# Rescheduling of the attention front end: first-layer input transposes, bank plan of the pool columns, key factors, pool outputs and first scores

A Trainium2 kernel in raw Bass, reviewed for correctness before it was run.

## The reference

~~~python
import jax
import jax.numpy as jnp
from jax import lax
import numpy as np
D_MODEL = 1024
BATCH = 1
SEQ = 256
DEPTH = 2
DEC_BATCH = 8
DEC_SEQ = 4
PAST_LEN = 2048
PAGE_SIZE = 128
POOL_WINDOWS = (2, 4, 8, 16)
N_POOL_GROUPS = len(POOL_WINDOWS)
POOL_GROUP = D_MODEL // 8
POOL_W = N_POOL_GROUPS * POOL_GROUP
POOL_STATE = max(POOL_WINDOWS) - 1
ATT_GROUPS = ((128, 1), (512, 4), (2048, 16))
N_ATT_GROUPS = len(ATT_GROUPS)
HEAD_DIM = 64
HEADS_PER_GROUP = D_MODEL // 128
N_ATT_HEADS = N_ATT_GROUPS * HEADS_PER_GROUP
GROUP_W = HEADS_PER_GROUP * HEAD_DIM
QKV_W = N_ATT_GROUPS * GROUP_W
ATT_OUT_W = GROUP_W
N_BRANCH = 2
IN_COLS = POOL_W + 3 * QKV_W + N_BRANCH * D_MODEL
Q_BLOCK = 128
ALIBI_MAX = 8.0
D_FF = ((8 * D_MODEL // 3 + 255) // 256) * 256
N_EXPERTS = 8
TOP_K = 2
D_FF_EXPERT = 7 * D_MODEL // 2
MOE_BLOCK_ROWS = 512
N_DENSE = (DEPTH + 1) // 2
N_MOE = DEPTH // 2
RMS_EPS = 1e-6
NEG_INF = -1e30
kernel_name = 'hybrid_pool_dilated_attn_decoder_step'
def rmsnorm(x, g):
    xf = x.astype(jnp.float32)
    y = xf * lax.rsqrt(jnp.mean(xf * xf, axis=-1, keepdims=True) + RMS_EPS)
    return (y * g.astype(jnp.float32)).astype(x.dtype)
def alibi_slopes():
    i = np.arange(1, N_ATT_HEADS + 1, dtype=np.float32)
    s = np.exp2(-ALIBI_MAX * i / N_ATT_HEADS).astype(np.float32)
    return jnp.asarray(s.reshape(N_ATT_GROUPS, HEADS_PER_GROUP))
def project(xn, w_in, q_gain, k_gain):
    b, l, _ = xn.shape
    z = xn @ w_in
    hs = (b, l, N_ATT_GROUPS, HEADS_PER_GROUP, HEAD_DIM)
    o = POOL_W
    u = z[..., :o]
    q = rmsnorm(z[..., o:o + QKV_W].reshape(hs), q_gain)
    k = rmsnorm(z[..., o + QKV_W:o + 2 * QKV_W].reshape(hs), k_gain)
    v = z[..., o + 2 * QKV_W:o + 3 * QKV_W].reshape(hs)
    gates = z[..., o + 3 * QKV_W:].reshape(b, l, N_BRANCH, D_MODEL)
    return u, q, k, v, gates
def causal_pool(u, pos):
    b, l, _ = u.shape
    uf = u.astype(jnp.float32)
    cp = jnp.concatenate([jnp.zeros((b, 1, POOL_W), jnp.float32), jnp.cumsum(uf, axis=1)], axis=1)
    means = []
    for gi, win in enumerate(POOL_WINDOWS):
        c = cp[..., gi * POOL_GROUP:(gi + 1) * POOL_GROUP]
        lagged = jnp.concatenate([jnp.zeros((b, win - 1, POOL_GROUP), jnp.float32), c[:, :l - win + 1]], axis=1)
        cnt = jnp.minimum(pos + 1, win).astype(jnp.float32)
        means.append((c[:, 1:] - lagged) / cnt[None, :, None])
    return jnp.concatenate(means, axis=-1) - uf
def pool_branch(u, pos, w_pool, pool_scale):
    b, l, _ = u.shape
    m = causal_pool(u, pos).reshape(b, l, N_POOL_GROUPS, POOL_GROUP)
    y = jnp.einsum('blgc,gcd->blgd', m, w_pool.astype(jnp.float32)).reshape(b, l, POOL_W)
    return (y * pool_scale.astype(jnp.float32)).astype(u.dtype)
def band_attention_prompt(q, k, v, dil, band, slopes):
    b, s, h, dh = q.shape
    l = s // dil
    nb = -(-l // Q_BLOCK)
    lp = nb * Q_BLOCK
    bb = b * dil
    def strided(t):
        return t.reshape(b, l, dil, h, dh).transpose(0, 2, 1, 3, 4).reshape(bb, l, h, dh).astype(jnp.float32)
    qs = jnp.pad(strided(q), ((0, 0), (0, lp - l), (0, 0), (0, 0))).reshape(bb, nb, Q_BLOCK, h, dh)
    def key_blocks(t):
        tp = jnp.pad(strided(t), ((0, 0), (Q_BLOCK, lp - l), (0, 0), (0, 0))).reshape(bb, nb + 1, Q_BLOCK, h, dh)
        return jnp.concatenate([tp[:, :-1], tp[:, 1:]], axis=2)
    kb, vb = key_blocks(k), key_blocks(v)
    qi = jnp.arange(Q_BLOCK)[:, None]
    kj = jnp.arange(2 * Q_BLOCK)[None, :]
    dist = qi - kj + Q_BLOCK
    key_idx = jnp.arange(nb)[:, None, None] * Q_BLOCK - Q_BLOCK + kj[None]
    valid = (dist >= 0) & (dist <= band) & (key_idx >= 0)
    sc = jnp.einsum('bnqhd,bnkhd->bnhqk', qs, kb) * (HEAD_DIM ** -0.5)
    sc = sc - slopes.astype(jnp.float32)[:, None, None] * (dist * dil).astype(jnp.float32)
    sc = jnp.where(valid[None, :, None], sc, NEG_INF)
    lse = jax.nn.logsumexp(sc, axis=-1)
    p = jnp.exp(sc - lse[..., None])
    o = jnp.einsum('bnhqk,bnkhd->bnqhd', p, vb).reshape(bb, lp, h, dh)[:, :l]
    o = o.reshape(b, dil, l, h, dh).transpose(0, 2, 1, 3, 4).reshape(b, s, h, dh)
    lse = lse.transpose(0, 1, 3, 2).reshape(bb, lp, h)[:, :l]
    lse = lse.reshape(b, dil, l, h).transpose(0, 2, 1, 3).reshape(b, s, h)
    return o, lse
def band_attention_sample(q, k_all, v_all, n_past, dil, band, slopes):
    t = q.shape[1]
    j = jnp.arange(band + 1)
    idx = n_past + jnp.arange(t)[:, None] - j[None, :] * dil
    valid = idx >= 0
    idx = jnp.maximum(idx, 0)
    kg = k_all[:, idx].astype(jnp.float32)
    vg = v_all[:, idx].astype(jnp.float32)
    sc = jnp.einsum('bthd,btjhd->bhtj', q.astype(jnp.float32), kg) * (HEAD_DIM ** -0.5)
    sc = sc - slopes.astype(jnp.float32)[:, None, None] * (j * dil).astype(jnp.float32)
    sc = jnp.where(valid, sc, NEG_INF)
    lse = jax.nn.logsumexp(sc, axis=-1)
    p = jnp.exp(sc - lse[..., None])
    o = jnp.einsum('bhtj,btjhd->bthd', p, vg)
    return o, lse.transpose(0, 2, 1)
def combine_groups(outs, lses):
    o = jnp.stack(outs, axis=0)
    w = jax.nn.softmax(jnp.stack(lses, axis=0), axis=0)
    y = jnp.sum(o * w[..., None], axis=0)
    return y.reshape(y.shape[0], y.shape[1], ATT_OUT_W)
def merge_branches(pool_o, att_o, gates, w_bp, w_ba, w_o):
    g = jax.nn.sigmoid(gates.astype(jnp.float32)).astype(pool_o.dtype)
    h = g[..., 0, :] * (pool_o @ w_bp) + g[..., 1, :] * (att_o @ w_ba)
    return h @ w_o
def swiglu_dense(x, w1, w3, w2):
    return (jax.nn.silu(x @ w1) * (x @ w3)) @ w2
def moe_rows_per_block(n_assign):
    r = 8
    while r < n_assign // N_EXPERTS and r < MOE_BLOCK_ROWS:
        r *= 2
    return r
def moe_swiglu(x, router_w, router_b, wg, wu, wd):
    shp = x.shape
    xf = x.reshape(-1, D_MODEL)
    n = xf.shape[0]
    logits = xf.astype(jnp.float32) @ router_w.astype(jnp.float32) + router_b.astype(jnp.float32)
    top_v, top_e = lax.top_k(logits, TOP_K)
    gate = jax.nn.softmax(top_v, axis=-1)
    a = n * TOP_K
    rows = moe_rows_per_block(a)
    n_blocks = -(-(a + N_EXPERTS * (rows - 1)) // rows)
    e_flat = top_e.reshape(-1)
    order = jnp.argsort(e_flat)
    e_sorted = e_flat[order]
    tok_sorted = (order // TOP_K).astype(jnp.int32)
    g_sorted = gate.reshape(-1)[order]
    counts = jnp.bincount(e_flat, length=N_EXPERTS)
    padded = (counts + rows - 1) // rows * rows
    start = jnp.cumsum(counts) - counts
    pend = jnp.cumsum(padded)
    pstart = pend - padded
    dest = pstart[e_sorted] + jnp.arange(a) - start[e_sorted]
    row_tok = jnp.full((n_blocks * rows,), n, dtype=jnp.int32).at[dest].set(tok_sorted)
    xb = jnp.concatenate([xf, jnp.zeros((1, D_MODEL), xf.dtype)], axis=0)[row_tok]
    xb = xb.reshape(n_blocks, rows, D_MODEL)
    blk_e = jnp.minimum(jnp.sum(jnp.arange(n_blocks)[:, None] * rows >= pend[None, :], axis=1), N_EXPERTS - 1)
    def expert_block(args):
        xblk, e = args
        return swiglu_dense(xblk, wg[e], wu[e], wd[e])
    yb = lax.map(expert_block, (xb, blk_e)).reshape(n_blocks * rows, D_MODEL)
    y = yb[dest] * g_sorted[:, None].astype(yb.dtype)
    out = jnp.zeros((n, D_MODEL), yb.dtype).at[tok_sorted].add(y)
    return out.reshape(shp)
def setup_inputs(seed: int = 0) -> dict:
    key = jax.random.key(seed)
    ks = jax.random.split(key, 32)
    f32 = jnp.float32
    def nrm(k, shape, scale):
        return jax.random.normal(k, shape, f32) * scale
    lw = [min(win, PAST_LEN) for win, _ in ATT_GROUPS]
    kvs = (HEADS_PER_GROUP, HEAD_DIM)
    return {
        'x_prompt': nrm(ks[0], (BATCH, SEQ, D_MODEL), 1.0),
        'x_sample': nrm(ks[1], (DEC_BATCH, DEC_SEQ, D_MODEL), 1.0),
        'state_pool': nrm(ks[2], (DEPTH, DEC_BATCH, POOL_STATE, POOL_W), 1.0),
        'cache_kv_g0': nrm(ks[3], (DEPTH, DEC_BATCH, lw[0], 2) + kvs, 1.0),
        'cache_kv_g1': nrm(ks[4], (DEPTH, DEC_BATCH, lw[1], 2) + kvs, 1.0),
        'cache_kv_g2': nrm(ks[5], (DEPTH, DEC_BATCH, lw[2], 2) + kvs, 1.0),
        'norm_attn': 1.0 + nrm(ks[6], (DEPTH, D_MODEL), 0.02),
        'w_in': nrm(ks[7], (DEPTH, D_MODEL, IN_COLS), D_MODEL ** -0.5),
        'q_norm': 1.0 + nrm(ks[8], (DEPTH, HEAD_DIM), 0.02),
        'k_norm': 1.0 + nrm(ks[9], (DEPTH, HEAD_DIM), 0.02),
        'w_pool': nrm(ks[10], (DEPTH, N_POOL_GROUPS, POOL_GROUP, POOL_GROUP), POOL_GROUP ** -0.5),
        'pool_scale': 1.0 + nrm(ks[11], (DEPTH, POOL_W), 0.02),
        'w_branch_pool': nrm(ks[12], (DEPTH, POOL_W, D_MODEL), POOL_W ** -0.5),
        'w_branch_attn': nrm(ks[13], (DEPTH, ATT_OUT_W, D_MODEL), ATT_OUT_W ** -0.5),
        'w_out': nrm(ks[14], (DEPTH, D_MODEL, D_MODEL), D_MODEL ** -0.5),
        'norm_ffn': 1.0 + nrm(ks[15], (DEPTH, D_MODEL), 0.02),
        'w1_dense': nrm(ks[16], (N_DENSE, D_MODEL, D_FF), D_MODEL ** -0.5),
        'w3_dense': nrm(ks[17], (N_DENSE, D_MODEL, D_FF), D_MODEL ** -0.5),
        'w2_dense': nrm(ks[18], (N_DENSE, D_FF, D_MODEL), D_FF ** -0.5),
        'router_w': nrm(ks[19], (N_MOE, D_MODEL, N_EXPERTS), D_MODEL ** -0.5),
        'router_b': nrm(ks[20], (N_MOE, N_EXPERTS), 0.01),
        'we_gate': nrm(ks[21], (N_MOE, N_EXPERTS, D_MODEL, D_FF_EXPERT), D_MODEL ** -0.5),
        'we_up': nrm(ks[22], (N_MOE, N_EXPERTS, D_MODEL, D_FF_EXPERT), D_MODEL ** -0.5),
        'we_down': nrm(ks[23], (N_MOE, N_EXPERTS, D_FF_EXPERT, D_MODEL), D_FF_EXPERT ** -0.5),
    }
def reference(x_prompt, x_sample, state_pool, cache_kv_g0, cache_kv_g1, cache_kv_g2,
              norm_attn, w_in, q_norm, k_norm, w_pool, pool_scale, w_branch_pool, w_branch_attn,
              w_out, norm_ffn, w1_dense, w3_dense, w2_dense, router_w, router_b,
              we_gate, we_up, we_down):
    slopes = alibi_slopes()
    caches = (cache_kv_g0, cache_kv_g1, cache_kv_g2)
    seq = x_prompt.shape[1]
    t_new = x_sample.shape[1]
    pos_p = jnp.arange(seq)
    pos_s = PAST_LEN - POOL_STATE + jnp.arange(POOL_STATE + t_new)
    xp, xs = x_prompt, x_sample
    pool_p, pool_s = [], []
    kv_p = [[] for _ in ATT_GROUPS]
    kv_s = [[] for _ in ATT_GROUPS]
    for layer in range(DEPTH):
        u, q, k, v, gates = project(rmsnorm(xp, norm_attn[layer]), w_in[layer], q_norm[layer], k_norm[layer])
        pool_o = pool_branch(u, pos_p, w_pool[layer], pool_scale[layer])
        outs, lses = [], []
        for gi, (win, dil) in enumerate(ATT_GROUPS):
            o, l = band_attention_prompt(q[:, :, gi], k[:, :, gi], v[:, :, gi], dil, win // dil, slopes[gi])
            outs.append(o)
            lses.append(l)
            keep = min(win, seq)
            kv_p[gi].append(jnp.stack([k[:, -keep:, gi], v[:, -keep:, gi]], axis=2))
        pool_p.append(u[:, -POOL_STATE:])
        att_o = combine_groups(outs, lses).astype(xp.dtype)
        xp = xp + merge_branches(pool_o, att_o, gates, w_branch_pool[layer], w_branch_attn[layer], w_out[layer])
        u, q, k, v, gates = project(rmsnorm(xs, norm_attn[layer]), w_in[layer], q_norm[layer], k_norm[layer])
        ext = jnp.concatenate([state_pool[layer].astype(u.dtype), u], axis=1)
        pool_o = pool_branch(ext, pos_s, w_pool[layer], pool_scale[layer])[:, POOL_STATE:]
        outs, lses = [], []
        for gi, (win, dil) in enumerate(ATT_GROUPS):
            c = caches[gi][layer].astype(k.dtype)
            n_past = c.shape[1]
            k_all = jnp.concatenate([c[:, :, 0], k[:, :, gi]], axis=1)
            v_all = jnp.concatenate([c[:, :, 1], v[:, :, gi]], axis=1)
            o, l = band_attention_sample(q[:, :, gi], k_all, v_all, n_past, dil, win // dil, slopes[gi])
            outs.append(o)
            lses.append(l)
            kv_s[gi].append(jnp.stack([k[:, :, gi], v[:, :, gi]], axis=2))
        pool_s.append(ext[:, -POOL_STATE:])
        att_o = combine_groups(outs, lses).astype(xs.dtype)
        xs = xs + merge_branches(pool_o, att_o, gates, w_branch_pool[layer], w_branch_attn[layer], w_out[layer])
        i = layer // 2
        if layer % 2 == 0:
            xp = xp + swiglu_dense(rmsnorm(xp, norm_ffn[layer]), w1_dense[i], w3_dense[i], w2_dense[i])
            xs = xs + swiglu_dense(rmsnorm(xs, norm_ffn[layer]), w1_dense[i], w3_dense[i], w2_dense[i])
        else:
            xp = xp + moe_swiglu(rmsnorm(xp, norm_ffn[layer]), router_w[i], router_b[i], we_gate[i], we_up[i], we_down[i])
            xs = xs + moe_swiglu(rmsnorm(xs, norm_ffn[layer]), router_w[i], router_b[i], we_gate[i], we_up[i], we_down[i])
    return (xp, xs,
            jnp.stack(pool_p), jnp.stack(pool_s),
            jnp.stack(kv_p[0]), jnp.stack(kv_s[0]),
            jnp.stack(kv_p[1]), jnp.stack(kv_s[1]),
            jnp.stack(kv_p[2]), jnp.stack(kv_s[2]))
_drawn_inputs = setup_inputs
def setup_inputs(seed=0):
    import zlib
    import numpy as np
    out = dict(_drawn_inputs(seed))
    spreads = {}
    factors = {'q_norm': 4.111, 'k_norm': 3.532, 'router_b': 2.983}
    for name, (base, spread) in spreads.items():
        noise = np.random.default_rng([zlib.crc32(name.encode()), seed]).standard_normal(out[name].shape)
        drawn = base * np.exp(spread * noise) if base else spread * noise
        out[name] = jnp.asarray(drawn.astype(out[name].dtype))
    for name, factor in factors.items():
        out[name] = (out[name] * factor).astype(out[name].dtype)
    return out
~~~

## The kernel before

This version passed the check below.

Parts that the change does not touch are left out, as marked.

~~~python
import numpy as np
from contextlib import ExitStack
import concourse.bass as bass
from concourse import mybir
from concourse.alu_op_type import AluOpType as ALU
F32 = mybir.dt.float32
I32 = mybir.dt.int32
U32 = mybir.dt.uint32
F32R = mybir.dt.float32r
ACT = mybir.ActivationFunctionType
AX = mybir.AxisListType
PART = 128
D = 1024
KT = D // PART
SEQ, DB, DS = 256, 8, 4
NS = DB * DS
T = SEQ + NS
LAYERS = 2
H, HD, G = 8, 64, 3
GW = H * HD
J = GW // PART
QKV = G * GW
HEADS = G * H
QUAD = 32
POOL_W = 512
PG = POOL_W // PART
IN_COLS = POOL_W + 3 * QKV + 2 * D
WINDOWS = (2, 4, 8, 16)
DIL = (1, 4, 16)
SPAN = (128, 512, 2048)
PAST = 2048
STATE = 15
FF = 2816
FT = FF // PART
NE, FE = 8, 3584
ET = FE // PART
EPS = 1e-6
MASKED = 1e33
NEG = -1e30
CH = 2048
RING = 5
SRING = 2
UNIT, UNITS_HELD = 512, 24
HB = 2
BH = DB // HB
ROWS = BH * DS * H
TT = ((0, 128), (128, 128), (256, 32))
SLOTS = 96
SB = SLOTS // QUAD
BLOCKS = 3
EW = (384, 512)
EA = (0, EW[0])
EXTRA = NE * (BLOCKS - 1)
ITEMS = NE + EXTRA
LOW, HIGH = 41216, 11984
SLOPES = np.exp2(-8.0 * np.arange(1, G * H + 1) / (G * H)).astype(np.float32).reshape(G, H)
def shape_constants():
# ... lines 58 to 62 left out
    for at, g, d in ((0, 0, 2 * p - keys), (SEQ, 0, 2 * p + 1 - keys), (2 * SEQ, 1, 2 * (p - f)), (2 * SEQ + PART, 2, 2 * (p - f))):
        ok = (d >= 0) & (d <= SPAN[g]) & (d % DIL[g] == 0)
        dist[:, at:at + d.shape[1]] = np.where(ok, d, MASKED)
    inv = np.zeros((PART, PG, 16))
    for g, w in enumerate(WINDOWS):
        inv[:, g] = 1.0 / np.minimum(np.arange(16) + 1, w)
# ... lines 69 to 90 left out
V_BEHIND = (2, 3, 3, 3, 3, 2, 2, 0)
# ... lines 92 to 98 left out
V_STEPS = value_steps()
def chunk_kinds():
    steps = ["W" if kind == "G" else "C" for kind, _ in V_STEPS]
    return ["W"] * N_IN + ["C"] * (N_CACHE // 2) + steps + ["W"] * (KT + N_DENSE)
class Tally:
    def __init__(self, sem, layer, before=0):
# ... lines 105 to 107 left out
class Banks:
    def __init__(self):
        self.where, self.uses, self.turn = {}, [0] * 8, {}
    def put(self, name, pool=tuple(range(8))):
        n = self.turn.get(pool, 0)
        self.turn[pool] = n + 1
        bank = pool[n % len(pool)]
        self.where[name] = (bank, self.uses[bank])
        self.uses[bank] += 1
KPOOL, ST_BANKS, O_BANKS, UPOOL, UKPOOL = (0, 1, 2, 3), (5, 4), (6, 7), (0, 1, 2, 3, 4), (6, 7)
def prompt_units():
    return [(j, qt) for j in range(J) for qt in range(2)]
UNITS = prompt_units()
NU = len(UNITS)
BLOCK_AT, BLOCK_W = (0, 256, 384), (256, 128, 128)
ACT_SCALED = 2
K_STORES = [(g, tt) for g in range(G) for tt in range(3) if (g, tt) != (0, 0)]
def cache_tiles():
    out = [(0, b, 0, b, None) for b in range(BH)]
    for g in (1, 2):
        for t in range(DS):
            out += [(1 + DS * (g - 1) + t, b, g, b, t) for b in range(BH)]
    return out
TILES = cache_tiles()
NT = len(TILES)
NQ = NT // BH
CACHE_SLOTS = 8
def copied_by_act(m):
    left = HB * NT - m
    return left in (8, 7, 6, 5, 4, 2) or left > 11 and m % 2 == 0
FIRST_STEP = 2
def step_tiles(v, part):
    at = BH * (v - FIRST_STEP) + 2 * part
    return [m for m in (at, at + 1) if 0 <= m < NT]
REST = step_tiles(NU, 1)[-1] + 1
SCORES_AT = 34
K_HOMES = 4
MAX_AT, EXP_AT, SCALE_AT, PT_AT = 3, 6, 9, 14
EX0_GATE = 4
AFTER = {5: [("ut", 0)], 7: [("ut", 1)], 9: [("st", 0)], 27: [("yp", c) for c in range(PG)]}
for _i in range(3):
    AFTER[16 + 2 * _i] = [("bc", 4 * _i + _x) for _x in range(4)]
    AFTER.setdefault(28 + 2 * _i, []).extend([("bc", 12 + 4 * _i + _x) for _x in range(4)])
ROW_TILES = {31: [("kt", 0), ("vt", 0)], 32: [("vt", 1)], 34: [("kt", 1)], 35: [("kt", 2), ("vt", 2)]}
for _n, _kinds in ROW_TILES.items():
    for _kind, _g in _kinds:
        AFTER.setdefault(_n, []).extend((_kind, _g, tt) for tt in range(3) if (_kind, _g, tt) != ("kt", 0, 0))
MEAN_AT = (14, 18, 22, 26)
SIX, SUMS = (0, 1, 2, 3, 4, 5), (6, 7)
def section_pre():
    return [(("xs", k), (1, 2, 3, 4, 5, 6, 7)) for k in range(KT)] + [(("x", tt, hf), (5, 6, 7)) for hf in range(2) for tt in range(3)]
def column_job(n):
    return ("z", n) if n < 24 else ("zv", n - 24)
def section_attention():
    js = [(("ssq", 0), None)]
    js += [(("u", c), None) for c in range(PG)]
    for n in range(36):
        if n in (2, 14):
            js.append((("hs", n // 12), SUMS))
        js.append((column_job(n), SIX))
        js += [(job, SIX) for job in AFTER.get(n, [])]
        if n == SCORES_AT:
            js += [(("S", 0, he), SUMS) for he in range(2)]
    for v in range(NU + 1):
        if v + 1 < NU:
            js += [(("S", v + 1, he), UPOOL) for he in range(2)]
        js += [(("kT", 0, m), UKPOOL) for m in step_tiles(v, 0)]
        if v >= 1:
            js.append((("O", v - 1), UPOOL))
        js += [(("kT", 0, m), UKPOOL) for m in step_tiles(v, 1)]
        if v < NU:
            js += [(("T", v, he), UPOOL) for he in range(2)]
    for half in range(HB):
        js.append((("ss", half), ST_BANKS))
        for n in range(0 if half else REST, NT):
            js.append((("kT", half, n), KPOOL))
            if half == 1 and n == PT_AT:
                js += [(("pt", 0), KPOOL), (("pn", 0), KPOOL)]
    js += [(("OS", half), O_BANKS) for half in range(HB)]
# ... lines 187 to 208 left out
GATE_BANKS, UP_BANKS, PAIR, FOUR, ALL = (0, 1, 2), (3, 4, 5), (6, 7), (6, 7, 4, 5), tuple(range(8))
# ... lines 210 to 232 left out
N_GAIN = 2 * KT + PG + 2
N_IN = (IN_COLS - 2 * D) // 256
N_CACHE = 2 * HB * (1 + 2 * BH)
N_MERGE = 3 * KT // 2 + KT // 2
N_ATT = N_IN + N_CACHE + N_MERGE
N_UP, N_DOWN = 2 * (FF // 256), FT // 2
N_DENSE = N_UP + N_DOWN
N_LAYER = N_ATT + N_DENSE
N_EXPERT = 4 * KT + ET // 2
def expert_chunks():
    size = [4 * EW[c // (2 * KT)] if c < 4 * KT else CH for c in range(N_EXPERT)]
    at, out, held = 0, [], []
    for c in list(range(N_EXPERT)) * 2:
        n = size[c] // UNIT
        assert at + n <= UNITS_HELD
        last = max([i for i, (a, k) in enumerate(held) if a < at + n and at < a + k], default=None)
        if len(held) >= N_EXPERT:
            out.append((UNIT * at, size[c], last - N_EXPERT))
# ... lines 251 to 254 left out
E_CHUNKS = expert_chunks()
E_SEMS = N_EXPERT // 2
C_CACHE, C_MERGE, C_UP, C_DOWN = N_IN, N_IN + N_CACHE, N_ATT, N_ATT + N_UP
assert N_LAYER % RING == 0 and N_EXPERT % E_SEMS == 0
N_SMALL = 7
R_CHOSEN, R_GAP = 17, 18
RPAD = 32
U_STORES = 1 + DB
KINDS = chunk_kinds()
C_OF = [c for c, kind in enumerate(KINDS) if kind == "W"]
W_OF = {c: w for w, c in enumerate(C_OF)}
NW_LAYER, NW_ATT = len(C_OF), sum(kind == "W" for kind in KINDS[:N_ATT])
NW = NW_LAYER + NW_ATT
CACHE_ORDER = {c: n for n, c in enumerate(c for c, kind in enumerate(KINDS) if kind == "C")}
CACHE_CHUNK = list(CACHE_ORDER)
W_MERGE, W_BRANCH, W_OUT, W_UP, W_DOWN = N_IN, N_IN + KT, N_IN + 3 * KT // 2, NW_ATT, NW_ATT + N_UP
# ... lines 271 to 274 left out
DMAS = [1] * (N_IN + N_CACHE + KT) + [2] * (KT // 2) + [1] * (KT // 2 + N_DENSE)
# ... lines 276 to 278 left out
def build(nc, io):
# ... lines 280 to 282 left out
    moe_start = [p + l + a for p, l, a in zip(pre_uses, layer_uses, plans["att"][2])]
    mplans = plan([("prep", section_moe_prep() + section_four(0, UP_BANKS)), ("first", section_moe_item(False, True)),
                   ("steady", section_moe_item(True, True)), ("last", section_moe_item(True, False)),
                   ("extra", section_moe_gather() + section_moe_item(False, False))])
    ctx = ExitStack()
    with ctx:
        sem = lambda name: ctx.enter_context(nc.semaphore(name))
        low_part = ctx.enter_context(nc.sbuf_tensor("low_part", [PART, LOW], F32))
        high_part = ctx.enter_context(nc.sbuf_tensor("high_part", [PART, HIGH], F32))
        psum = ctx.enter_context(nc.psum_tensor("psum", [PART, 8, 512], F32))
        place = {"at": 0}
        def take(n, at=None):
            if at is None:
                at = place["at"]
                place["at"] = at + -(-n // 8) * 8
            return at
        def view(at, *shape):
            n = int(np.prod(shape))
            assert at + n <= LOW or LOW <= at and at + n <= LOW + HIGH, (at, n)
            flat = low_part[:, at:at + n] if at < LOW else high_part[:, at - LOW:at - LOW + n]
            if len(shape) == 1:
# ... lines 304 to 350 left out
        UW = 16 + SEQ + DB * (STATE + DS)
# ... lines 352 to 609 left out
        def _(e):
# ... lines 611 to 627 left out
            def send_attention(L):
                for c in range(N_IN):
                    send(L, c, [(view(slot(c), KT, 256), columns(io["w_in"][L], 256 * c))])
                    if (L, c) == (0, 1):
# ... lines 632 to 680 left out
            def send_item(ex, seq):
                down = io["we_down"][0, ex].rearrange("(f p) n -> p f n", p=PART)
                for c in range(N_EXPERT):
                    at, n, last_held = E_CHUNKS[c]
                    if isinstance(seq, int) and seq == 0 and at + n > RING * CH:
                        e.wait_ge(split_used, NW)
                    e.wait_ge(expert_used, seq * N_EXPERT + N_EXPERT + last_held + 1)
# ... lines 688 to 705 left out
            def store_again():
# ... lines 707 to 709 left out
                e.wait_ge(y_stored, 96)
            through_extras(e, lambda x, seq, kind: send_item(x // (BLOCKS - 1), seq), store_again)
            e.wait_ge(y_stored, 48)
        @block.tensor
        def _(e):
            done = []
            def signal(r, inc):
                if inc is not None:
                    r.then_inc(inc, 1)
                elif done:
                    r.then_inc(done.pop(0), 1)
            def mm(out, lhsT, rhs, start, stop, inc=None, mixed=False):
                signal(e.matmul(out, lhsT, rhs, start=start, stop=stop, skip_group_check=mixed), inc)
            def mm3(out, lhsT, rhs, start, stop, inc=None):
                for n, (a, b) in enumerate(((0, 0), (0, 1), (1, 0))):
                    mm(out, lhsT[a], rhs[b], start and n == 0, stop and n == 2, inc if n == 2 else None)
            def turn(out, in_, inc=None):
                signal(e.transpose(out, in_, ident[0:in_.shape[0], 0:in_.shape[0]]), inc)
# ... lines 728 to 734 left out
                if k == 0:
                    S.wait_free(e, ("ssq", 1))
                e.wait_ge(sq_ready.sem, sq_ready.at(L, 8 + k + 1))
                mm(S.ps(("ssq", 1))[:, 0:T], ones, work[:, k, :], k == 0, k == KT - 1,
                   full[S.bank(("ssq", 1))] if k == KT - 1 else None)
            def router_tile(k):
                job = ("rl", 0)
                if k == 0:
                    prep.wait_free(e, job)
                    e.wait_ge(router_scaled, KT)
                att_sec(1).wait_read(e, ("wo", k))
                mm(prep.ps(job)[0:RPAD, 0:T], router[:, k, :], xT[:, k, :], k == 0, k == KT - 1, mixed=True)
                e.wait_ge(sq_ready.sem, sq_ready.at(1, 8 + k + 1))
                mm(prep.ps(job)[RPAD:2 * RPAD, 0:T], ones[:, 0:RPAD], work[:, k, :], k == 0, k == KT - 1,
                   full[prep.bank(job)] if k == KT - 1 else None, mixed=True)
            def chunk(L, w):
                e.wait_ge(lo_ready, L * NW_LAYER + w + 1)
                return w_split[(L * NW_LAYER + w) % SRING]
            def project(S, job, w, rhs, n=KT, normed=None, merged=None):
                S.wait_free(e, job)
                for k in range(n):
                    if normed is not None:
                        e.wait_ge(xl_ready.sem, normed + k + 1)
                    if merged is not None:
                        e.wait_ge(ml_ready.sem, merged + k + 1)
                    mm3(S.ps(job)[:, 0:T], [w(0, k), w(1, k)], [rhs[0][:, k, :], rhs[1][:, k, :]], k == 0, k == n - 1,
                        full[S.bank(job)] if k == n - 1 else None)
            def turn_x(tt, hf):
                job, n = ("x", tt, hf), TT[tt][1]
                pre.wait_free(e, job)
                for i in range(4):
                    turn(pre.ps(job)[:, i * 128:i * 128 + n], x_raw[0:n, tt, (4 * hf + i) * 128:(4 * hf + i + 1) * 128],
                         full[pre.bank(job)] if i == 3 else None)
            e.wait_ge(ident_loaded, 16)
            e.wait_ge(gains_loaded, 16 * N_SMALL)
            att_sec(0).wait_free(e, ("ssq", 0))
            turn(att_sec(0).ps(("ssq", 0))[:, 0:LAYERS * N_GAIN], gain_raw[0:LAYERS * N_GAIN, :], full[att_sec(0).bank(("ssq", 0))])
            e.wait_ge(rows_scaled, 3)
            for k in range(KT):
                pre.wait_free(e, ("xs", k))
                for tt, (a, n) in enumerate(TT):
                    turn(pre.ps(("xs", k))[:, a:a + n], x_scaled[0:n, tt, 128 * k:128 * (k + 1)],
                         full[pre.bank(("xs", k))] if tt == 2 else None)
            e.wait_ge(ones_set, 3)
            xn_parts = [xn_split[:, 0], xn_split[:, 1]]
            def attention(L):
                S = att_sec(L)
                if L == 1:
                    ssq(L, S, 0)
                def column_tile(job, c, normed=None):
                    w = chunk(L, c // 2).rearrange("p a (k n) -> p a k n", k=KT)
                    project(S, job, lambda a, k: w[:, a, k, 128 * (c % 2):128 * (c % 2 + 1)], xn_parts, normed=normed)
                    if c % 2 == 1:
                        done.append(split_used)
                def head_sums(c):
                    job, row = ("hs", c // 12), c % 12 // 4
                    if row == 0:
                        S.wait_free(e, job)
                    if (L, c) == (0, 0):
                        e.wait_ge(small_loaded, 16)
                    e.wait_ge(hsq_ready.sem, hsq_ready.at(L, c + 4))
                    for i in range(4):
                        mm(S.ps(job)[QUAD * i:QUAD * (i + 1), 0:T], band[:, QUAD - 2 * row:2 * QUAD - 2 * row],
                           head_sq[:, (c + i) % KT, :], row == 0, row == 2,
                           full[S.bank(job)] if (row, i) == (2, 3) else None, mixed=True)
                def head_factors(c):
                    if c == 0:
                        e.wait_ge(spread_loaded, 16 * (L + 1))
                    e.wait_ge(hrstd_ready.sem, hrstd_ready.at(L, c // 12 + 1))
                    for i in range(4):
                        S.wait_free(e, ("bc", c + i))
                    row = c % 12 // 4
                    for i in range(4):
                        p = slice(QUAD * i, QUAD * (i + 1))
                        mm(S.ps(("bc", c + i))[:, 0:T], v_tok[p, 0, 2, 128 * row:128 * (row + 1)],
                           head_rms[p, c // 12, :], True, True, full[S.bank(("bc", c + i))])
                def turn_rows(job, tile, a, n, count=4, strided=False):
                    S.wait_free(e, job)
                    for i in range(count):
# ... lines 814 to 816 left out
                def scores(v):
# ... lines 818 to 820 left out
                    for g in range(G):
                        at, w = BLOCK_AT[g], BLOCK_W[g]
                        for he in range(2):
                            p = slice(64 * he, 64 * he + 64)
                            keys = kT[p, 4 * g + j, 0:SEQ]
                            mm(S.ps(("S", v, he))[:, at:at + w], tile_tokens(qT[p, 4 * g + j, 0:SEQ], qt),
                               tile_tokens(keys, qt) if g else keys, True, True,
                               full[S.bank(("S", v, he))] if g == G - 1 else None)
                for c in range(PG):
                    column_tile(("u", c), c, xl_ready.at(L, 0) if c == 0 else None)
                    if L == 0 and c < 2:
                        for tt in range(3):
                            turn_x(tt, c)
                for n in range(36):
                    column_tile(column_job(n), PG + n)
                    if 5 <= n < 26 and n % 4 == 1:
                        head_sums(n - 5)
                    for job in AFTER.get(n, []):
                        kind, i = job[0:2]
                        if kind == "bc":
                            if i % 4 == 0:
                                head_factors(i)
                        elif job == ("ut", 0):
                            S.wait_read(e, ("u", PG - 1))
                            turn_rows(job, lambda k: uflat[:, k, 16:16 + SEQ], SEQ - STATE, STATE)
                        elif job == ("ut", 1):
                            turn_rows(job, lambda k: u_new[:, k, :], 0, NS)
                        elif kind == "st":
                            S.wait_free(e, job)
                            e.wait_ge(state_loaded, 16 * (L + 1))
                            for k in range(PG):
                                turn(S.ps(job)[:, 120 * k:120 * (k + 1)], stateraw[0:120, 128 * k:128 * (k + 1)],
                                     full[S.bank(job)] if k == PG - 1 else None)
                        elif kind == "yp":
                            e.wait_ge(wpool_loaded, 16 * (L + 1))
                            S.wait_free(e, job)
                            e.wait_ge(mean_ready.sem, mean_ready.at(L, 2 * i + 2))
                            mm(S.ps(job)[:, 0:T], w_pool[:, i, :], pooled[:, i, :], True, True, full[S.bank(job)])
                        elif kind == "kt":
                            S.wait_read(e, ("bc", 12 + 4 * i + 3))
                            turn_rows(job, lambda k: kT[:, 4 * i + k, :], *TT[job[2]])
                        else:
                            S.wait_read(e, ("zv", 4 * i + 3))
                            turn_rows(job, lambda k: vT[i][:, k, :], *TT[job[2]], strided=i > 0 and job[2] < 2)
                    if n == SCORES_AT:
                        S.wait_read(e, ("bc", 23))
                        scores(0)
                def turn_probs(v):
# ... lines 869 to 907 left out
                def score_new(half):
# ... lines 909 to 911 left out
                    for g in range(G):
                        for j in range(J):
                            mm(S.ps(job)[:, 160 * g + 128:160 * (g + 1)],
                               q_all[:, 4 * g + j].rearrange("p b t h -> p (b t h)"), kT[:, 4 * g + j, SEQ:T],
                               g == 0 and j == 0, False, mixed=True)
                def score_chunk(q):
                    half, n0 = q // NQ, q % NQ * BH
# ... lines 919 to 921 left out
                    for j in range(J):
                        for n in range(n0, n0 + BH):
# ... lines 924 to 929 left out
                            mm(S.ps(job)[32 * b:32 * b + 32, 160 * g:160 * g + 128], qs,
                               cacheT[L][(BH * q + b) % CACHE_SLOTS][:, j, :], False, (n0 + BH, j) == (NT, J - 1), inc, mixed=True)
                def turn_s_probs(half):
                    e.wait_ge(s_p.sem, s_p.at(L, half + 1))
# ... lines 934 to 939 left out
                LAG = 2
# ... lines 941 to 1022 left out
            def ffn():
                S = dense_sec
# ... lines 1025 to 1047 left out
            P = prep
# ... lines 1049 to 1096 left out
            def item(i, seq, kind):
                I = item_sec(seq, kind)
# ... lines 1099 to 1139 left out
                def four_outputs(i):
# ... lines 1141 to 1143 left out
                    for f in (2 * i, 2 * i + 1):
                        at, x = hidden_place(f)
                        at = 128 * at + QUAD * x
                        for r in range(SB):
                            job, last = ("ed", r // 2), f == ET - 1 and r in (1, 2)
                            for y in range(4):
                                mm(I.ps(job)[QUAD * y:QUAD * (y + 1), 256 * (r % 2):256 * (r % 2 + 1)], hT[:, r, at:at + QUAD],
                                   w[:, f % 2, 256 * y:256 * (y + 1)], (f, r % 2) == (0, 0), f == ET - 1,
                                   full[I.bank(job)] if last and y == 3 else None, mixed=True)
                    done.append(expert_used)
                for k in range(KT):
                    if kind == "first":
                        if k + 2 < KT:
                            gather_four(P, 0, k + 2)
                        P.wait_read(e, ("xa", 0, k))
                    if kind == "steady" and i == 4:
                        item_sec(0, "first").wait_read(e, ("xa", 1, k))
                    four_columns(0, 0, k)
                    if kind == "first":
                        if k == 0:
                            e.wait_ge(m_hot, 6)
                        gather_four(I, 1, k)
                    if k in (1, 3, 5) and kind in ("steady", "last"):
                        if k == 1:
                            for bank in PAIR:
# ... lines 1169 to 1186 left out
                for i in range(ET // 2):
# ... lines 1188 to 1191 left out
                    if i == 2:
                        for r in range(SB):
                            turn_hidden(1, r)
                if not ahead:
                    I.wait_read(e, ("ed", 0))
                    I.wait_read(e, ("ed", 1))
                    for tt in range(3):
                        combine("co", tt)
                    assert not done
            through_items(e, item)
            through_extras(e, item)
        @block.scalar
        def _(e):
# ... lines 1205 to 1210 left out
            def norm(L, S, i, w, after=None):
                for k in range(KT if i == 0 else 0):
                    if after is not None:
                        square(after, "fd", k)
                    else:
# ... lines 1216 to 1246 left out
            def first_norm():
# ... lines 1248 to 1255 left out
                e.wait_ge(first_rstd, 2)
                e.activation(x_scaled[0:NS, 2, :], x_raw[0:NS, 2, :], ACT.Copy, scale=rstd_first[0:NS, 2:3]).then_inc(rows_scaled, 1)
                split_high(0, 0)
                e.wait_ge(gain_ready.sem, gain_ready.at(0, 1))
# ... lines 1260 to 1264 left out
            def attention(L):
                S = att_sec(L)
# ... lines 1267 to 1275 left out
                def scale(u):
                    e.wait_ge(rden_ready.sem, rden_ready.at(L, u + 1))
                    e.activation(probs[u % 4], probs[u % 4], ACT.Copy, scale=stats[:, 32 + u:33 + u]).then_inc(p_first.sem, 1)
                split_high(L, 2)
                for n in range(37):
                    if n % 2 == 0 and n // 2 + 3 < N_IN:
                        split_high(L, n // 2 + 3)
                    c = n - 1
                    if 0 <= c < 24:
                        if c == 20:
                            e.wait_ge(u_stored, 16 * U_STORES * (L + 1))
                        S.wait_full(e, ("z", c))
                        e.activation(head_sq[:, c % KT, :], S.ps(("z", c))[:, 0:T], ACT.Square).then_inc(hsq_ready.sem, 1)
                        S.freed(e.activation(qT[:, c, :] if c < 12 else kT[:, c - 12, :], S.ps(("z", c))[:, 0:T], ACT.Copy),
                                ("z", c))
                    elif c >= 24:
                        v = c - 24
                        copy(S, ("zv", v), vT[v // 4][:, v % 4, :], S.ps(("zv", v))[:, 0:T])
                        if c == 35:
                            soften(0)
                            soften(1)
                    if c in (13, 25):
                        job = ("hs", (c - 13) // 12)
                        S.wait_full(e, job)
                        S.freed(e.activation(head_rms[:, job[1], :], S.ps(job)[:, 0:T], ACT.Sqrt,
                                             bias=eps[:, 0:1], scale=1.0 / HD), job)
                    for job in AFTER.get(c, []):
                        if job[0] == "vt":
                            _, g, tt = job
                            count = TT[tt][1]
                            copy(S, job, v_tok[0:count, tt, g, :], S.ps(job)[0:count])
                def cache_copy(m):
                    if copied_by_act(m):
                        wait_cache_slot(e, L, S, m)
                        copy(S, ("kT", m // NT, m % NT), cacheT[L][m % CACHE_SLOTS], S.ps(("kT", m // NT, m % NT))
                             .rearrange("p (j m) -> p j m", j=J))
                scale(0)
# ... lines 1313 to 1335 left out
                for n in range(KT):
# ... lines 1337 to 1346 left out
                    elif n == 2:
                        S.wait_read(e, ("yp", PG - 1))
                        e.activation(branch_split[0][:, 0], poolT, ACT.Copy).then_inc(bh_ready.sem, 1)
                for i in range(KT // 2):
# ... lines 1351 to 1361 left out
            def merge_high(e, L, c):
                e.wait_ge(merged_ready.sem, merged_ready.at(L, c + 1))
                e.activation(merged_split[0][:, c, :], merged[:, c, :], ACT.Copy).then_inc(mh_ready.sem, 1)
            def sample_exp(e, L, half):
                e.wait_ge(s_max.sem, s_max.at(L, half + 1))
# ... lines 1367 to 1380 left out
            def ffn():
                S = dense_sec
# ... lines 1383 to 1407 left out
            P = prep
# ... lines 1409 to 1436 left out
            def item(i, seq, kind):
                I = item_sec(seq, kind)
# ... lines 1439 to 1470 left out
        def _(e):
# ... lines 1472 to 1528 left out
            e.wait_ge(first_rstd, 2)
            e.tensor_scalar(x_scaled[:, 0, :], x_raw[:, 0, :], rstd_first[:, 0:1], None, ALU.mult).then_inc(rows_scaled, 1)
            copy(att_sec(0), ("ssq", 0), gains, att_sec(0).ps(("ssq", 0))[:, 0:LAYERS * N_GAIN])
            att_sec(0).wait_read(e, ("ssq", 0))
            u_all = uflat[:, :, 16 + SEQ:].rearrange("p g (b s) -> p g b s", b=DB)
            def attention(L):
                S = att_sec(L)
                at = 0
                for count in (KT, KT, PG, 1, 1):
                    r = e.tensor_copy(gain[:, at:at + count], gains[:, LAYERS * at + L * count:LAYERS * at + (L + 1) * count])
                    at += count
# ... lines 1540 to 1547 left out
                e.wait_ge(ones_set, 3 + L)
                for c in range(PG):
                    if c == 2:
                        split_low(L, 2)
# ... lines 1552 to 1556 left out
                    S.freed(e.tensor_copy(u_all[:, c, :, STATE:], ps[:, SEQ:T].rearrange("p (b t) -> p b t", b=DB)), job)
                    if L == 0 and c < 2:
                        for tt in range(3):
                            x_tiles(tt, c)
# ... lines 1561 to 1579 left out
                    j, qt = UNITS[v]
                    job, p = ("S", v, he), probs[u % 4]
                    S.wait_full(e, job)
                    for g in range(G):
                        at, w = BLOCK_AT[g], BLOCK_W[g]
                        table = SEQ * qt if g == 0 else 2 * SEQ + PART * (g - 1)
                        r = e.scalar_tensor_tensor(out=p[:, at:at + w], in0=dist[:, table:table + w],
                                                   scalar=-float(SLOPES[g, 2 * j + he]), in1=S.ps(job)[:, at:at + w],
                                                   op0=ALU.mult, op1=ALU.add)
                    S.freed(r, job)
                    S.wait_read(e, job)
                    e.tensor_reduce(stats[:, u:u + 1], p, AX.X, ALU.max, negate=True).then_inc(max_ready.sem, 1)
                def inverted(u):
                    e.wait_ge(exp_ready.sem, exp_ready.at(L, u + 1))
                    e.reciprocal(stats[:, 32 + u:33 + u], stats[:, 16 + u:17 + u]).then_inc(rden_ready.sem, 1)
                rows = 0
                for n in range(37):
                    c = n - 1
                    pooled_first = ("yp", 0) in AFTER.get(c, [])
                    if n % 2 == 0 and n // 2 + 3 < N_IN and not pooled_first:
                        split_low(L, n // 2 + 3)
                    if c == SCORES_AT + 1:
                        inverted(0)
                        inverted(1)
                    if c in (13, 25):
                        half = (c - 13) // 12
                        S.wait_read(e, ("hs", half))
                        e.reciprocal(head_rms[:, half, :], head_rms[:, half, :]).then_inc(hrstd_ready.sem, 1)
                    for job in AFTER.get(c, []):
                        kind, i = job[0:2]
                        if kind == "bc":
                            S.wait_full(e, job)
                            S.wait_read(e, ("z", i))
                            t, g = (qT[:, i, :], q_gain) if i < 12 else (kT[:, i - 12, :], gain[:, N_GAIN - 1:N_GAIN])
                            S.freed(e.scalar_tensor_tensor(out=t, in0=t, scalar=g, in1=S.ps(job)[:, 0:T],
                                                           op0=ALU.mult, op1=ALU.mult), job)
                        elif job == ("ut", 0):
                            copy(S, job, utok[0][0:STATE, :], S.ps(job)[0:STATE])
                        elif job == ("ut", 1):
                            copy(S, job, utok[1][0:NS, :], S.ps(job)[0:NS])
                        elif kind == "st":
                            S.wait_full(e, job)
                            for g in range(PG):
                                r = e.tensor_copy(u_all[:, g, :, 0:STATE], S.ps(job)[:, 120 * g:120 * (g + 1)]
                                                  .rearrange("p (b s) -> p b s", b=DB))
                            S.freed(r, job)
                        elif kind == "yp":
                            S.wait_full(e, job)
                            S.freed(e.tensor_scalar(poolT[:, i, :], S.ps(job)[:, 0:T], gain[:, 16 + i:17 + i], None, ALU.mult), job)
                        elif kind == "kt":
                            count = TT[job[2]][1]
                            if rows >= K_HOMES:
                                e.wait_ge(k_stored[rows % K_HOMES], 16 * (L * (len(K_STORES) // K_HOMES) + rows // K_HOMES))
                            copy(S, job, k_tok[rows % K_HOMES][0:count], S.ps(job)[0:count])
                            rows += 1
                    if pooled_first:
                        split_low(L, n // 2 + 3)
                    if c in MEAN_AT:
                        mean(MEAN_AT.index(c))
                    if c == SCORES_AT:
                        biased(0)
                        biased(1)
                def cache_copy(m):
                    if not copied_by_act(m):
                        wait_cache_slot(e, L, S, m)
                        copy(S, ("kT", m // NT, m % NT), cacheT[L][m % CACHE_SLOTS], S.ps(("kT", m // NT, m % NT))
                             .rearrange("p (j m) -> p j m", j=J))
                for v in range(NU + 1):
                    for he in range(2):
                        if v + 1 < NU:
                            biased(2 * (v + 1) + he)
                        if he == 1 and v + 1 < NU:
                            inverted(2 * (v + 1))
                        for m in step_tiles(v, he):
# ... lines 1654 to 1707 left out
                def merge_low(c):
                    e.wait_ge(mh_ready.sem, mh_ready.at(L, c + 1))
                    e.tensor_tensor(merged_split[1][:, c, :], merged[:, c, :], merged_split[0][:, c, :].bitcast(F32), ALU.subtract)\
                        .then_inc(ml_ready.sem, 1)
                for n in range(KT):
# ... lines 1713 to 1745 left out
            def ffn():
                S = dense_sec
# ... lines 1748 to 1766 left out
            P = prep
# ... lines 1768 to 1860 left out
            def item(i, seq, kind):
                I = item_sec(seq, kind)
# ... lines 1863 to 1938 left out
        def _(e):
# ... lines 1940 to 1944 left out
            e.wait_ge(first_rstd, 2)
            e.tensor_scalar(x_scaled[:, 1, :], x_raw[:, 1, :], rstd_first[:, 1:2], 1.0, ALU.mult, ALU.mult).then_inc(rows_scaled, 1)
            def attention(L):
                S = att_sec(L)
# ... lines 1949 to 1952 left out
                if L == 1:
                    e.wait_ge(router_loaded, 32)
                    e.wait_ge(gain_ready.sem, gain_ready.at(1, 2))
                    for k in range(KT):
                        e.tensor_scalar(router[:, k, :], router[:, k, :], gain[:, KT + k:KT + k + 1], 1.0, ALU.mult, ALU.mult)\
                            .then_inc(router_scaled, 1)
                S.wait_read(e, ("ut", 0))
                e.dma_start(io["pool_prompt"][L, 0], utok[0][0:STATE, :]).then_inc(u_stored, 16)
                S.wait_read(e, ("ut", 1))
                for b in range(DB):
                    e.dma_start(io["pool_sample"][L, b, STATE - DS:STATE, :], utok[1][DS * b:DS * (b + 1), :])\
                        .then_inc(u_stored, 16)
                S.wait_read(e, ("st", 0))
                n = 0
                for g in range(PG):
# ... lines 1968 to 2040 left out
_INS = ["x_prompt", "x_sample", "state_pool", "cache_kv_g0", "cache_kv_g1", "cache_kv_g2", "norm_attn", "w_in", "q_norm",
        "k_norm", "w_pool", "pool_scale", "w_branch_pool", "w_branch_attn", "w_out", "norm_ffn", "w1_dense", "w3_dense",
        "w2_dense", "router_w", "router_b", "we_gate", "we_up", "we_down"]
_OUTS = [("y_prompt", (1, SEQ, D)), ("y_sample", (DB, DS, D)), ("pool_prompt", (LAYERS, 1, STATE, POOL_W)),
# ... lines 2045 to 2047 left out
def kernel(**inputs):
# ... lines 2049 to 2054 left out
    io = {n[3:]: nc.dram_tensor(n, a.shape, mybir.dt.from_np(a.dtype), kind="ExternalInput").ap() for n, a in arrays.items()}
    for name, shape in _OUTS:
        io[name] = nc.dram_tensor("out_" + name, shape, F32, kind="ExternalOutput").ap()
# ... lines 2058 to 2061 left out
~~~

## The change

The change aims to shorten the tensor engine's path into attention. In layer 0 only three input transposes run up front, and the other five are issued inside the first column projection, whose output gets a bank that no transpose uses. The key normalisation factors and the first score pair move earlier. The pool output products, which are needed only at the merge, move to a free slot near the end of the projection loop.

~~~diff
--- before.py
+++ after.py
@@ -139,16 +139,17 @@
 def step_tiles(v, part):
     at = BH * (v - FIRST_STEP) + 2 * part
     return [m for m in (at, at + 1) if 0 <= m < NT]
 REST = step_tiles(NU, 1)[-1] + 1
-SCORES_AT = 34
+SCORES_AT = 32
 K_HOMES = 4
 MAX_AT, EXP_AT, SCALE_AT, PT_AT = 3, 6, 9, 14
 EX0_GATE = 4
-AFTER = {5: [("ut", 0)], 7: [("ut", 1)], 9: [("st", 0)], 27: [("yp", c) for c in range(PG)]}
+AFTER = {5: [("ut", 0)], 7: [("ut", 1)], 9: [("st", 0)], 33: [("yp", c) for c in range(PG)]}
+KEY_FACTORS_AT = (27, 28, 30)
 for _i in range(3):
     AFTER[16 + 2 * _i] = [("bc", 4 * _i + _x) for _x in range(4)]
-    AFTER.setdefault(28 + 2 * _i, []).extend([("bc", 12 + 4 * _i + _x) for _x in range(4)])
+    AFTER.setdefault(KEY_FACTORS_AT[_i], []).extend([("bc", 12 + 4 * _i + _x) for _x in range(4)])
 ROW_TILES = {31: [("kt", 0), ("vt", 0)], 32: [("vt", 1)], 34: [("kt", 1)], 35: [("kt", 2), ("vt", 2)]}
 for _n, _kinds in ROW_TILES.items():
     for _kind, _g in _kinds:
         AFTER.setdefault(_n, []).extend((_kind, _g, tt) for tt in range(3) if (_kind, _g, tt) != ("kt", 0, 0))
@@ -159,9 +160,9 @@
 def column_job(n):
     return ("z", n) if n < 24 else ("zv", n - 24)
 def section_attention():
     js = [(("ssq", 0), None)]
-    js += [(("u", c), None) for c in range(PG)]
+    js += [(("u", c), (c,)) for c in range(PG)]
     for n in range(36):
         if n in (2, 14):
             js.append((("hs", n // 12), SUMS))
         js.append((column_job(n), SIX))
@@ -749,12 +750,14 @@
                    full[prep.bank(job)] if k == KT - 1 else None, mixed=True)
             def chunk(L, w):
                 e.wait_ge(lo_ready, L * NW_LAYER + w + 1)
                 return w_split[(L * NW_LAYER + w) % SRING]
-            def project(S, job, w, rhs, n=KT, normed=None, merged=None):
+            def project(S, job, w, rhs, n=KT, normed=None, merged=None, turned=False):
                 S.wait_free(e, job)
                 for k in range(n):
                     if normed is not None:
+                        if turned and k + 3 < KT:
+                            turn_scaled(k + 3)
                         e.wait_ge(xl_ready.sem, normed + k + 1)
                     if merged is not None:
                         e.wait_ge(ml_ready.sem, merged + k + 1)
                     mm3(S.ps(job)[:, 0:T], [w(0, k), w(1, k)], [rhs[0][:, k, :], rhs[1][:, k, :]], k == 0, k == n - 1,
@@ -768,23 +771,26 @@
             e.wait_ge(ident_loaded, 16)
             e.wait_ge(gains_loaded, 16 * N_SMALL)
             att_sec(0).wait_free(e, ("ssq", 0))
             turn(att_sec(0).ps(("ssq", 0))[:, 0:LAYERS * N_GAIN], gain_raw[0:LAYERS * N_GAIN, :], full[att_sec(0).bank(("ssq", 0))])
-            e.wait_ge(rows_scaled, 3)
-            for k in range(KT):
+            def turn_scaled(k):
                 pre.wait_free(e, ("xs", k))
                 for tt, (a, n) in enumerate(TT):
                     turn(pre.ps(("xs", k))[:, a:a + n], x_scaled[0:n, tt, 128 * k:128 * (k + 1)],
                          full[pre.bank(("xs", k))] if tt == 2 else None)
+            e.wait_ge(rows_scaled, 3)
+            for k in range(3):
+                turn_scaled(k)
             e.wait_ge(ones_set, 3)
             xn_parts = [xn_split[:, 0], xn_split[:, 1]]
             def attention(L):
                 S = att_sec(L)
                 if L == 1:
                     ssq(L, S, 0)
                 def column_tile(job, c, normed=None):
                     w = chunk(L, c // 2).rearrange("p a (k n) -> p a k n", k=KT)
-                    project(S, job, lambda a, k: w[:, a, k, 128 * (c % 2):128 * (c % 2 + 1)], xn_parts, normed=normed)
+                    project(S, job, lambda a, k: w[:, a, k, 128 * (c % 2):128 * (c % 2 + 1)], xn_parts, normed=normed,
+                            turned=L == 0 and normed is not None)
                     if c % 2 == 1:
                         done.append(split_used)
                 def head_sums(c):
                     job, row = ("hs", c // 12), c % 12 // 4
@@ -1290,9 +1296,9 @@
                                 ("z", c))
                     elif c >= 24:
                         v = c - 24
                         copy(S, ("zv", v), vT[v // 4][:, v % 4, :], S.ps(("zv", v))[:, 0:T])
-                        if c == 35:
+                        if c == SCORES_AT + 1:
                             soften(0)
                             soften(1)
                     if c in (13, 25):
                         job = ("hs", (c - 13) // 12)
@@ -1594,10 +1600,10 @@
                     e.reciprocal(stats[:, 32 + u:33 + u], stats[:, 16 + u:17 + u]).then_inc(rden_ready.sem, 1)
                 rows = 0
                 for n in range(37):
                     c = n - 1
-                    pooled_first = ("yp", 0) in AFTER.get(c, [])
-                    if n % 2 == 0 and n // 2 + 3 < N_IN and not pooled_first:
+                    factors_first = c in KEY_FACTORS_AT
+                    if n % 2 == 0 and n // 2 + 3 < N_IN and not factors_first:
                         split_low(L, n // 2 + 3)
                     if c == SCORES_AT + 1:
                         inverted(0)
                         inverted(1)
@@ -1631,9 +1637,9 @@
                             if rows >= K_HOMES:
                                 e.wait_ge(k_stored[rows % K_HOMES], 16 * (L * (len(K_STORES) // K_HOMES) + rows // K_HOMES))
                             copy(S, job, k_tok[rows % K_HOMES][0:count], S.ps(job)[0:count])
                             rows += 1
-                    if pooled_first:
+                    if factors_first and n % 2 == 0 and n // 2 + 3 < N_IN:
                         split_low(L, n // 2 + 3)
                     if c in MEAN_AT:
                         mean(MEAN_AT.index(c))
                     if c == SCORES_AT:
~~~

## The check

The check is the build for the chip, then a run in the instruction-level simulator with its race detector on. The run must end, and the outputs must be finite and agree with the reference within bounds. The ways it can end:

A. it passes
B. a data race: two accesses to the same memory (SBUF, PSUM or DRAM) that nothing orders, a PSUM bank conflict among them
C. a semaphore race: a wait that different increments can meet, or an increment or clear that is not ordered with a wait and can change what the wait sees
D. deadlock or hang: instructions wait on each other for ever, whether the build finds the cycle, the simulator stops, or the run times out
E. NaN or inf turns up in an output or on the way
F. wrong values: finite, but they differ from the reference by more than the check allows
G. a read of memory that was never written or still holds another tile's data, or an access out of bounds
H. the build refuses the kernel: no space, an operand or instruction that the hardware rules do not allow, or a check of the builder such as low-precision accumulation
I. the chip stops the program with an error

## The review, before the run

**Transposes inside the first projection.** `turn_scaled` runs for k = 0, 1, 2. `project` then issues k+3 for k = 0..4, so all eight are covered once. The `xs` pool is (1..7): xs 0..6 take banks 1..7 and xs 7 returns to bank 1.
- `u 0` now takes bank 0, behind only `ssq 0`. Per-bank order on the tensor engine is bank 0: ssq 0, u 0; bank 1: xs 0, xs 7, u 1; bank 2: xs 1, u 2; bank 3: xs 2, u 3. This matches the plan order.
- xs 7 is issued at k = 4. By then `xl_ready` has passed four tiles, so xs 0 has been consumed.
- The open group in bank 0 survives. The Trainium skill's PSUM page says a starting matmul clears written-bits only in its own bank, and the transposes go elsewhere.
- `done` is empty during `u 0`, so the extra transposes cannot misplace a `split_used` increment.
- `column_tile` calls `chunk(L, 0)`, which waits for `lo_ready` before xs 3 exists. If the vector engine ran its first `split_low` after the whole norm loop, this would deadlock. Scalar calls `split_high(0, 0)` before its loop. The vector lines are not shown, but the existing per-k `xl_ready` wait only makes sense with the same order.

**Banks on `SIX`, recounted.**
- Tile 27: zv3 in bank 0, bc12–15 in 1–4.
- Tile 28: zv4 in 5, bc16–19 in 0–3.
- Tile 29: zv5 in 4.
- Tile 30: zv6 in 5, bc20–23 in 0–3.
- Tile 31: zv7 in 4, row tiles in 5, 0, 1, 2, 3.
- Tile 32: zv8 in 4, vt1 in 5, 0, 1.
- Tile 33: zv9 in 2, yp in 3, 4, 5, 0.
- Tile 34: zv10 in 1, kt1 in 2, 3, 4.
- Tile 35: zv11 in 5, then 0, 1, 2, 3, 4, 5.

Each previous occupant is released by a scalar or vector step that does not need the waiting tensor work. For example, bc12–15 follow z22, z23, zv0 and zv1, and yp0–3 follow vt0.2, zv8, vt1.0 and vt1.1. The job count on `SIX` is unchanged, so any later jobs on `SIX` start from the same banks. Cross-engine reuse is guarded by `wait_free`.

**Key factors at 27.** `head_sums(20)` ends at tile 25. The square root and reciprocal run at c = 25, and `head_factors(12)` waits for `hrstd_ready` 2. That is in time.

**Weight splits.** Splits run for even n up to 32. Only n = 28 is both even and in `KEY_FACTORS_AT` (c = 27), so chunk 17 is split once, after the factors. Its high half needs the `split_used` of chunk 15, which rides on tile 28's first matmul. That tile needs only bank 5 (zv2) and chunk 16. At n = 30, chunk 18 needs tile 30's first matmul, which needs zv4 and chunk 17. There is no cycle.

**Scores at 32.** `scores(0)` waits for bc23, consumed at c = 30. In the projection loop, banks 6 and 7 held only `hs`. `biased` runs at c = 32, and `soften` and `inverted` at c = 33. `soften` was re-keyed to `SCORES_AT + 1`, so maximum, exponent and reciprocal keep their order. Neither wait depends on yp, which vector handles after `inverted`.

**Row stores.** The order of `kt` tiles is unchanged, so the `k_stored` counts hold. The spread matrix in `v_tok[p, 0, 2, ...]` is last read at tile 30 and overwritten by vt2 at tile 35.

**Least trusted place.** yp reads `pooled` and `w_pool` at tile 33 instead of 27. In between, scalar writes `vT` and `v_tok`, and vector writes `k_tok` and `probs[0]`, `probs[1]`. The memory map is not shown and some sharing exists: the `u_stored` wait at c = 20 points that way. If `pooled` shared bytes with one of those, the result could be a race or wrong values. The visible sharing is either waited for or ordered by tensor program order, and the later consumer of `poolT` waits by name on `("yp", PG - 1)`. The buffers live in this phase come to roughly the space available, so such an overlap is not forced.

**Numerics.** No operand, dtype or accumulation order changes.

Chances: A 0.70, B 0.12, C 0.01, D 0.09, E 0.01, F 0.03, G 0.02, H 0.01, I 0.01.

Forecast: A.

## The result

The version passed the check. It also gave the right result on a Trainium2 chip.

## An earlier try

An earlier version of this change deadlocked:

~~~text
DeadlockException: Deadlock detected!
simulate(): machine quiescent with 12 timeline(s) still parked — deadlock:
  core 0 I-1576: parked on SemWait { wait: SyncWait { sync_type: semaphore, id: 109, ant_name: Some("psum_free1"), wait_mode: sem_ge_imm, wait_value: Some(3), wait_reg: None }, receive_overhead_ns: 12 }
  core 0 I-18567: parked on SemWait { wait: SyncWait { sync_type: semaphore, id: 104, ant_name: Some("psum_full4"), wait_mode: sem_ge_imm, wait_value: Some(1), wait_reg: None }, receive_overhead_ns: 8 }
  core 0 I-18569: parked on DeviceAcquire { device: Engine { engine: Activation, component: WAIT_STAGE }, role: OTHER, parts: DeviceParts { mask: 65535, mode: 0 } }
  core 0 I-18571: parked on DeviceAcquire { device: Engine { engine: Activation, component: WAIT_STAGE }, role: OTHER, parts: DeviceParts { mask: 65535, mode: 0 } }
  core 0 I-18573: parked on DeviceAcquire { device: Engine { engine: Activation, component: WAIT_STAGE }, role: OTHER, parts: DeviceParts { mask: 65535, mode: 0 } }
  core 0 I-18575: parked on DeviceAcquire { device: Engine { engine: Activation, component: WAIT_STAGE }, role: OTHER, parts: DeviceParts { mask: 65535, mode: 0 } }
[cut]
~~~

From that version to this one:

~~~diff
--- before.py
+++ after.py
@@ -155,19 +155,19 @@
         AFTER.setdefault(_n, []).extend((_kind, _g, tt) for tt in range(3) if (_kind, _g, tt) != ("kt", 0, 0))
 MEAN_AT = (14, 18, 22, 26)
 SIX, SUMS = (0, 1, 2, 3, 4, 5), (6, 7)
 def section_pre():
     return [(("xs", k), (1, 2, 3, 4, 5, 6, 7)) for k in range(KT)] + [(("x", tt, hf), (5, 6, 7)) for hf in range(2) for tt in range(3)]
 def column_job(n):
     return ("z", n) if n < 24 else ("zv", n - 24)
 def section_attention():
     js = [(("ssq", 0), None)]
-    js += [(("u", c), None) for c in range(PG)]
+    js += [(("u", c), (c,)) for c in range(PG)]
     for n in range(36):
         if n in (2, 14):
             js.append((("hs", n // 12), SUMS))
         js.append((column_job(n), SIX))
         js += [(job, SIX) for job in AFTER.get(n, [])]
         if n == SCORES_AT:
             js += [(("S", 0, he), SUMS) for he in range(2)]
     for v in range(NU + 1):
         if v + 1 < NU:
~~~

## Which parts matter

Each of these was run through the same check:

- the change without its part at lines 143 to 143 (from `SCORES_AT = 34`) of the kernel before: passed the check

## Why

**The bank of the first projection decides the outcome.** In code order on the tensor engine, `project` first runs `S.wait_free(e, job)` for `u 0`. Only then does it enter the loop that calls `turn_scaled(k + 3)`. With the pool (1, 2, 3, 4, 5, 6, 7), `xs 0` to `xs 6` take banks 1 to 7 and `xs 7` takes bank 1 again. `xs 3` is issued at k = 0 of that loop and `xs 7` at k = 4. The wait therefore stands before the last five transposes, and it must not depend on the release of any of them.

The earlier try shows this. It differs from the passing version only in the pool of the `u` jobs: `None` against `(c,)`. It parked one wait on `psum_free1` at 3 and another on `psum_full4` at 1.

Bank 4's first job is `xs 3`, so the second wait fits its reader. Activation instructions with nearby numbers are parked on that engine's wait stage. The first wait fits `u 0` planned into bank 1 behind `xs 0` and `xs 7`. The waiter, `wait_free`, precedes the holder, `turn_scaled(7)`, in the same in-order stream, so neither `xs 3` nor `xs 7` could be issued.

**With `(c,)`, each wait looks back only at issued work.** `u 0` takes bank 0, where at most `ssq 0` came before. `u 1`, `u 2` and `u 3` take banks 1, 2 and 3, behind `xs 0` and `xs 7`, `xs 1`, and `xs 2`. All of those are issued before the projection of `u 0` ends.

**The lookahead itself.** The first three transposes come from `range(3)` and the rest from k+3 with `k + 3 < KT`, so all eight are issued once. At k = 4 the loop has already passed four `xl_ready` steps, so `xs 0` is consumed before `xs 7` asks for bank 1. A start of two tiles with the same offset would leave `xs 2` unissued and its reader waiting (not run).

**The open accumulation.** `xs 4` to `xs 7` are issued while the group of `u 0` is open in bank 0, and they write banks 5, 6, 7 and 1. The Trainium skill's PSUM page says a starting write clears written-bits only in its own bank. On the chip, a transpose placed in bank 0 could lose partial sums without an error (not run).

**Scores.** `scores(0)` at tile 32 waits with `S.wait_read(e, ("bc", 23))`, and the vector engine handles `bc 23` at c = 30. `biased` runs at c = 32, while `soften` and `inverted` run at c = 33. `soften` follows the constant through `SCORES_AT + 1`. The run that kept `SCORES_AT = 34` also passed, so the rest of the change does not depend on that move.

**Banks 0 to 5.** There are 42 jobs on `SIX` before tile 27, so tile 27 starts at bank 0. The total in the projection loop is 84, a multiple of six, both before and after the change. The order of `kt` tiles is unchanged, which keeps the `k_stored` counts.

**Not settled.** The lines that resolve `None` to a bank and compute the wait value are left out, so the number 3 is not derived here. The `xs` jobs alone give bank 1 two earlier uses. The position of the vector engine's first `split_low` and the memory map around `pooled` are left out too. For those, the passing run with its race detector is the evidence. Whether `factors_first` is needed or only saves time was not run.

## On a chip

The shown result says that this version also gave the right result on a Trainium2 chip, so the main gap of a simulator pass is closed for that run. The Trainium skill's PSUM page says that the written-bits that an earlier kernel left in PSUM persist within a process. Nothing shown covers repeated runs or other timings on the chip.

## The review in hindsight

The forecast was right. The deciding step was the per-bank order: "`u 0` now takes bank 0, behind only `ssq 0`", followed by the order for banks 1 to 3 and the remark that `xs 7` is issued at k = 4. That is the property the earlier try lacked.

One real flaw is the weighting. The review checked that the new plan is consistent but did not say what the old `None` pool would have done once the transposes moved behind `S.wait_free(e, job)`. Asking that would have pointed to `(c,)` as the part to check first, although the lines that resolve `None` are not printed. The least-trusted place was given instead to a possible overlap of `pooled` with other buffers, for which no printed line spoke beyond the `u_stored` wait. Neither a race there nor a deadlock showed up in the run.

The `SIX` recount, the `split_used` argument for chunk 17 and the score order hold as written.

## What to carry to other kernels

When producers are moved from before a consumer's slot wait to after it in the same engine's program, list every earlier holder of that slot and check that each is issued before the wait and that its release needs nothing issued after the wait. If one is issued after it, the engine waits on its own later work, as the earlier try here did. Giving the consumer a bank that the moved jobs never use, and whose earlier holders' release needs nothing issued after the wait, removes the dependency. It also keeps an open accumulation group apart from their starting writes, which clear the written-bits of their own bank.
